# A change to a kernel

A Trainium2 kernel in raw Bass. Each change is traced through the code before it is run; then its result is given, and at the end why.

## The inputs

From the reference program:

~~~python
D_MODEL = 1024
BATCH = 1
SEQ = 256
DEPTH = 2
GRID_W = 64
CTX_LEN = 256
EPS = 1e-6
MLA_HEADS = 8
Q_LORA = 256
KV_LORA = 128
QK_NOPE = 64
QK_ROPE = 32
V_HEAD = 64
QK_HEAD = QK_NOPE + QK_ROPE
ROPE_BASE = 10000.0
Q_BLOCK = 128
FNET_GROUPS = 4
FNET_GROUP_DIM = 64
FNET_C = FNET_GROUPS * FNET_GROUP_DIM
CONV_C = 256
CONV_W = 31
N_BRANCH = 3
PEER_HEADS = 8
N_KEYS = 128
N_EXPERTS = N_KEYS * N_KEYS
D_KEY = 128
PEER_TOPK = 16
PEER_CHUNK = 128
KV_IN = KV_LORA + QK_ROPE
REST_SPLITS = [Q_LORA, Q_LORA + FNET_C, Q_LORA + FNET_C + 2 * CONV_C]
IN_COLS = KV_IN + Q_LORA + FNET_C + 2 * CONV_C + N_BRANCH * D_MODEL
HEAD_DIM = 64
N_HEADS = D_MODEL // HEAD_DIM
SWA_Q_HEADS = N_HEADS // 2
SWA_KV_HEADS = max(1, SWA_Q_HEADS // 4)
MOBA_HEADS = N_HEADS - SWA_Q_HEADS
SWA_WIDTH = SWA_Q_HEADS * HEAD_DIM
SWA_KV_WIDTH = SWA_KV_HEADS * HEAD_DIM
MOBA_WIDTH = MOBA_HEADS * HEAD_DIM
MIX_WIDTH = SWA_WIDTH + MOBA_WIDTH
SWA_WINDOW = 128
SWA_BLOCK = 128
MOBA_BLOCK = 256
def setup_inputs(seed=0):
    out = dict(first_inputs(seed))
    for name, value in second_inputs(seed + 1).items():
        if name != "x":
            out[name + "_2"] = value
    return out
def setup_inputs(seed=0):
    import zlib
    import numpy as np
    out = dict(_drawn_inputs(seed))
    spreads = {}
    factors = {'ctx': 3.669,
     'g_norm1': 6.839,
     'g_ckv': 8.0,
     'g_cq': 8.0,
     'g_qn': 8.0,
     'g_kn': 8.0,
     'b_dw': 6.181,
     'g_cln': 8.0,
     'b_cln': 8.0,
     'g_norm2': 4.405,
     'ada_b_2': 8.919,
     'mix_b_in_2': 20.298,
     'attn_sinks_2': 18.407,
     'group_gain_2': 22.096,
     'norm_pre_2': 6.517,
     'norm_post_2': 7.055}
    for name, (base, spread) in spreads.items():
        noise = np.random.default_rng([zlib.crc32(name.encode()), seed]).standard_normal(out[name].shape)
        drawn = base * np.exp(spread * noise) if base else spread * noise
        out[name] = __import__('jax').numpy.asarray(drawn.astype(out[name].dtype))
    for name, factor in factors.items():
        out[name] = (out[name] * factor).astype(out[name].dtype)
    return out
~~~

## The kernel

This version passes the check below. Parts that the changes do not touch are left out, as marked.

~~~python
import math
from collections import deque
from contextlib import contextmanager
import concourse.bass as bass
import numpy as np
from concourse import mybir
F32 = mybir.dt.float32
U32 = mybir.dt.uint32
ALU = mybir.AluOpType
ACT = mybir.ActivationFunctionType
AX = mybir.AxisListType.X
P = 128
D = 1024
KD = D // P
S = 256
# ... lines 16 to 32 left out
FIRSTS = 16
TB = 8
DFF = 2816
FCH = 256
# ... lines 37 to 40 left out
EARLY = 24
LATE_W = 384
# ... lines 43 to 47 left out
        self.sem, self.n = sem, 0
def done(eng, ins, sig):
    sig.n = sig.n + 1
    ins.then_inc(sig.sem, 1)
    eng.wait_ge(sig.sem, sig.n)
# ... lines 53 to 64 left out
class Program:
    def __init__(self, nc, a, out, scratch):
        self.nc, self.a, self.out, (self.scratch, self.kept, self.later_gates) = nc, a, out, scratch
# ... lines 68 to 110 left out
        self.psc = nc.psum_tensor("ps", [P, 8, 512], F32)
        self.ps = self.psc.__enter__()
        self.held.append(self.psc)
        self.xT = sb("xT", [P, KD, 2 * S])
        self.hT = sb("hT", [P, KD, 2 * S])
        self.ones = sb("ones", [P, P])
        self.ident = sb("ident", [P, P])
# ... lines 118 to 121 left out
        self.both = sb("both", [P, 2])
# ... lines 123 to 129 left out
    def opening(self, cols, weights, units, bias0):
        nc, a, ps, mod, xT, ident = self.nc, self.a, self.ps, self.mod, self.xT, self.ident
        cond, raw, wide, both = self.cond, self.condraw, self.wide, self.both
        first = len(self.held)
        row = [self.sb("row", [P, 512]) for _ in range(2)]
        flat = self.wring[:].rearrange("p s n -> p (s n)")
        with self.phase("condd", "turnd", "biasd", "loaded", "w0", "w1", "w2", "w3", "act_done", "cleared", "summed", "rowed", "copied",
# ... lines 137 to 146 left out
                sp.dma_start(ident[:], a["ident"]).then_inc(turnd.sem, 16)
# ... lines 148 to 181 left out
            def _(dve):
# ... lines 183 to 187 left out
                for u in range(units):
                    dve.wait_ge(turned.sem, u + 1)
                    got = ps[:, 4 + u % 4, 0:8].rearrange("p (n c) -> p n c", c=2)
# ... lines 191 to 204 left out
        nc, ps, xT, mod, mT = self.nc, self.ps, self.xT, self.mod, self.qT
# ... lines 206 to 248 left out
    def norm_act(self, act, at, rooted, scaled, normed):
        run, hT, rstd = self.nc.scalar.activation, self.hT, self.rstd
# ... lines 251 to 256 left out
    def norm_dve(self, dve, at, affd, rooted, scaled):
        v, hT, xT, rstd = self.nc.vector, self.hT, self.xT, self.rstd
# ... lines 259 to 287 left out
    def mixer(self, l, T, mods=None):
        nc, ps, a, xT, hT = self.nc, self.ps, self.a, self.xT, self.hT
        aff, rstd, mod, modraw, cols, ones, ident = self.aff, self.rstd, self.mod, self.modraw, self.cols, self.ones, self.ident
# ... lines 291 to 354 left out
        with self.phase(*names) as (
# ... lines 356 to 361 left out
            m_in = (m0, m1, m2)
# ... lines 363 to 385 left out
            def _(pe):
                mm = nc.tensor.matmul
# ... lines 388 to 718 left out
            def _(dve):
                v = nc.vector
                def own(ins):
                    done(dve, ins, ownd)
# ... lines 723 to 849 left out
    def merge(self, l, at, T, ahead, later):
        weights, place, blocks, parts = later
        width = blocks * P // parts
        modraw, cond, ones = self.modraw, self.cond, self.ones
# ... lines 854 to 857 left out
        nc, ps, hT, branch = self.nc, self.ps, self.hT, self.branch
# ... lines 859 to 862 left out
        with self.phase("w0", "w1", "full", "sig", "prod", "added", "m0", "m1", "weighted", "reduced", "kept",
                        ahead=ahead) as (block, w0, w1, full, sig, prod, added, m0, m1, weighted, reduced, kept):
            w, m_in = (w0, w1), (m0, m1)
# ... lines 866 to 927 left out
            def _(dve):
                v = nc.vector
                def part(d, s, q):
# ... lines 931 to 952 left out
    def merge_routing(self, l, weights, ahead):
        nc, ps, hT, branch, xT, mod = self.nc, self.ps, self.hT, self.branch, self.xT, self.mod
        gate, esel, ids, ident = self.gate, self.esel, self.ids, self.ident
# ... lines 956 to 1143 left out
    def route_pick(self, dve, sig, part, heads=slice(0, H1)):
# ... lines 1145 to 1164 left out
    def route_gate(self, dve, sig, exped, t, nth, heads=slice(0, H1)):
# ... lines 1166 to 1181 left out
    def scores_first(self, l, first_tile, weights, heads, ahead=None, mods=None):
        nc, ps, a, hT = self.nc, self.ps, self.a, self.hT
# ... lines 1184 to 1191 left out
        with self.phase("loaded", "w1", "full", "copied", "sfull", "first", "rest", "dve_done", "stored0", "stored1",
# ... lines 1193 to 1196 left out
            st, m_in = (st0, st1), (m0, m1, m2, m3)
# ... lines 1198 to 1335 left out
    def hybrid(self, l, mods):
        nc, ps, a, ident, wring = self.nc, self.ps, self.a, self.ident, self.wring
        G, htok, dots, wgt = self.G, self.htok, self.dots, self.wgt
        xT, hT, mod, eid, gate, esel = self.xT, self.hT, self.mod, self.eid, self.gate, self.esel
# ... lines 1340 to 1384 left out
        with self.phase("turned", "hready", "scored", "routed", "shifted", "exped",
# ... lines 1386 to 1390 left out
            m_in = (m0, m1)
# ... lines 1392 to 1397 left out
            def _(sp):
# ... lines 1399 to 1426 left out
                for e in range(NE):
# ... lines 1428 to 1430 left out
                    q, part = (e - 1) // FIRSTS - 2, (e - 1) % FIRSTS
# ... lines 1432 to 1437 left out
            def _(pe):
# ... lines 1439 to 1476 left out
                def down(e):
# ... lines 1478 to 1576 left out
            def _(dve):
# ... lines 1578 to 1624 left out
                def add(n):
# ... lines 1626 to 1636 left out
                    else:
                        ins = v.scalar_tensor_tensor(acc, v_row, wgt[:, s, j:j + 1], acc, ALU.mult, ALU.add)
# ... lines 1639 to 1689 left out
    def experts(self, l, weights):
        tiles = 2
        nc, ps, a, ident = self.nc, self.ps, self.a, self.ident
        htok, acc, junk, dots, wgt, diag = self.htok, self.acc, self.junk, self.dots, self.wgt, self.diag
        xT, hT, mod, eid, gate = self.xT, self.hT, self.mod, self.eid, self.gate
# ... lines 1695 to 1703 left out
        PARTS = [(0, slice(0, 1)), (0, slice(1, 2)), (0, slice(2, 4)), (0, slice(4, 8)), (1, slice(0, 8))]
# ... lines 1705 to 1734 left out
        with self.phase("turned", "hready", "dotted", "gelud", "weighed", "summed", "diagd", "mixed", "joined", "turned2",
# ... lines 1736 to 1742 left out
            stored = (st0, st1, st2, st3)
# ... lines 1744 to 1835 left out
            def _(act):
                def copy_h(t):
                    act.wait_ge(turned.sem, t + 1)
                    for b in range(2):
                        nc.scalar.activation(htok[:, t % 2, b * 512:(b + 1) * 512], ps[:, 6 + b, :], ACT.Copy).then_inc(hready.sem, 1)
                def copy_row(h):
                    act.wait_ge(rowfull.sem, h + 1)
                    if h >= 4:
                        act.wait_ge(stored[h % 4].sem, 16 * (h // 4))
                    nc.scalar.activation(bias_row[:, h % 4, :], ps[:, 4 + h % 2, :], ACT.Copy).then_inc(rowed.sem, 1)
                def out(h):
                    act.wait_ge(sfull.sem, h + 1)
                    nc.scalar.activation(sc[:, 2 * h:2 * h + 2, :].rearrange("p a n -> p (a n)"), ps[:, 4 + h % 2, 0:256],
                                         ACT.Copy).then_inc(first.sem, 1)
                    nc.scalar.activation(later[:, h, :], ps[:, 4 + h % 2, 256:512], ACT.Copy).then_inc(rest.sem, 1)
# ... lines 1851 to 1864 left out
                def join_first():
                    act.wait_ge(mixed.sem, pe_before(NG))
                    for b in range(2):
                        nc.scalar.activation(acc[:, 0, b * 512:(b + 1) * 512], ps[:, mixed_banks(0) + b, :], ACT.Copy).then_inc(joined.sem, 1)
                self.norm_act(act, 0, rooted, scaled, normed)
                for h in range(H1):
# ... lines 1871 to 1873 left out
                    nc.scalar.activation(qp[:, h % 2, :], ps[:, h % 4, 0:S], ACT.Copy).then_inc(copied.sem, 1)
# ... lines 1875 to 1903 left out
            def _(sp):
                sp.dma_start(slot(1), weights(1)).then_inc(w1.sem, 16)
                for G in range(ALL):
                    if G in row_at:
                        if row_at[G][0] == 0:
                            sp.wait_ge(listed.sem, len(PARTS))
# ... lines 1910 to 1912 left out
                        for h in row_at[G]:
                            sp.wait_ge(rowed.sem, h + 1)
                            sp.dma_start(self.scratch[h, 0:P * 512].rearrange("(p j) -> p j", j=512),
                                         bias_row[:, h % 4, :]).then_inc(stored[h % 4].sem, 16)
                for k in range(4):
                    sp.wait_ge(stored[k].sem, 64)
            @block.vector
            def _(dve):
# ... lines 1921 to 1935 left out
                def add_up(G):
                    t, n = G // NG, G % NG
                    o = acc[:, t % 2, :]
                    for j in range(by_dve(G)):
# ... lines 1940 to 1942 left out
                        else:
                            ins = v.scalar_tensor_tensor(o, v_of(G, j), w, o, ALU.mult, ALU.add)
# ... lines 1945 to 2008 left out
    def first_layer(self, l, both):
        nc, a = self.nc, self.a
        T = 2 * S if both else S
        hT = self.hT
# ... lines 2013 to 2023 left out
        ada = self.modulation_weights(a["ada_w"][l], 1)
# ... lines 2025 to 2046 left out
        self.hff = sb("hff", [P, 2, 2, S])
        self.sgf = sb("sgf", [P, 2, 2, S])
# ... lines 2049 to 2059 left out
        self.lsum = sb("lsum", [P, (72 - EARLY) * P])
        self.room = sb("room", [P, 6144])
    def second_block(self):
        nc, ps, a, ones, ident, cond = self.nc, self.ps, self.a, self.ones, self.ident, self.cond
        xT, hT, out, modraw = self.xT, self.hT, self.out, self.modraw
        rows, hff, sgf, cols_of, x2, yc, coef, gaterows = (
            self.rows, self.hff, self.sgf, self.cols_of, self.x2, self.yc, self.coef, self.gaterows)
        junk, stat, eps, affs, shifts, att, lsum = self.junk2, self.stat, self.eps, self.affs, self.shifts, self.att, self.lsum
        NCH, PARTS = DFF // FCH, (72 - EARLY) * P // LATE_W
        NP = 8
        wflat = self.wring[:].rearrange("p s n -> p (s n)")
        xflat = xT[:].rearrange("p k t -> p (k t)")
# ... lines 2072 to 2074 left out
        pt = xflat[:, 3072:4096].rearrange("p (s n) -> p s n", s=2)
        lslot = room[:].rearrange("p (q k n) -> p q k n", q=2, k=KD)
# ... lines 2077 to 2086 left out
        KORDER = (0, 4, 1, 5, 2, 6, 3, 7)
# ... lines 2088 to 2090 left out
        def bank(t, c):
            return ps[:, 2 * t + c, :]
        def ffn_slot(F, j):
            return (j + FLIP[F]) % 2
        def nth(F, j):
            return sum(ffn_slot(f, i) == ffn_slot(F, j) for f in range(F + 1) for i in range(NCH) if f < F or i <= j)
        def mix_slot(l, u):
            return ((1, 0, 1, 1, 0)[u] + FLIP[2 * l]) % 2
        def nth_mix(l, u):
            return sum(mix_slot(m, i) == mix_slot(l, u) for m in range(l + 1) for i in (0, 1, 2, 4) if m < l or i <= u)
        def up_slot(s, q):
# ... lines 2102 to 2107 stand in the diff
        def heads_of(j):
            return (j, j + 4) if j < 4 else (HA + 2 * (j - 4), HA + 2 * (j - 4) + 1)
        def pair(x, j):
            if j < 4:
# ... lines 2112 to 2114 left out
            b = self.bias[t]
            if j < 4:
                return b[:, 0:HA, :].rearrange("p (c j) n -> p j c n", c=2)[:, j]
            return b[:, HA + 2 * (j - 4):HA + 2 * (j - 4) + 2, :]
# ... lines 2119 to 2130 stand in the diff
                def load_gates(X):
                    if X:
                        sp.wait_ge(coefd.sem, X)
                    sp.dma_start(gaterows[:].rearrange("p a n -> p (a n)"),
                                 a["gate_rows"][X:X + 1, :].to_broadcast([P, 2 * D])).then_inc(gated.sem, 16)
                def load_rows(l):
                    sp.dma_start(rows[:], a["rows_second"][l:l + 1, :].to_broadcast([P, VW + HA])).then_inc(rowsd.sem, 16)
# ... lines 2138 to 2144 stand in the diff
                            sp.wait_ge(gu.sem, 2 * NCH * F + 2 * (j - 1))
                        elif F == 2:
                            sp.wait_ge(gu.sem, 2 * NCH * F - 2 * (1 - j))
# ... lines 2148 to 2151 left out
                        for q, src in enumerate((wg, wu)):
                            sp.dma_start(up_slot(s, q), src[:, j * FCH:(j + 1) * FCH].rearrange("(k p) n -> p k n", p=P)).then_inc(wgu[s].sem, 16)
                        if j >= 2:
                            sp.wait_ge(down.sem, (NCH - 1) * F + j - 1)
                        elif F == 2:
                            sp.wait_ge(*((down.sem, (NCH - 1) * F) if j == 0 else (yfull.sem, 12)))
                        elif f and j == 0:
                            sp.wait_ge(yfull.sem, 4 * (3 * l + 2))
                        sp.dma_start(down_slot(s), wd[j * FCH:(j + 1) * FCH, :].rearrange("(k p) n -> p k n", p=P)).then_inc(wdn[s].sem, 16)
                        if j == 0 and F == 2:
# ... lines 2162 to 2173 stand in the diff
                        sp.dma_start(proj_slot(l, u), w_all[:, :, at[u]:at[u] + W[u]]).then_inc(sig.sem, 16)
                    for u in range(2):
                        sp.wait_ge(gu.sem, 2 * NCH * (2 * l + 1) - 2 * (1 - u))
                        load(u, wm[mix_slot(l, u)])
                    sp.wait_ge(down.sem, (NCH - 1) * (2 * l + 1))
# ... lines 2179 to 2198 left out
                for i in range(4):
                    t, c = divmod(i, 2)
                    sp.wait_ge(xd.sem, 4 * 6 + i + 1)
                    sp.dma_start(out[t * P:(t + 1) * P, c * 512:(c + 1) * 512], x2[:, t, c * 512:(c + 1) * 512]).then_inc(stored.sem, 16)
                sp.wait_ge(stored.sem, 64)
            @block.gpsimd
            def _(pool):
                for l in range(2):
                    pool.wait_ge(weighted.sem, KD * PARTS * (l + 1))
                    pool.memset(kbd, 0.0).then_inc(zeroed.sem, 1)
            @block.tensor
            def _(pe):
                mm = nc.tensor.matmul
                def turn_h(E):
                    for t in range(2):
                        for g in range(2):
                            pe.wait_ge((ha, hb)[g].sem, 2 * E + t + 1)
                            for k in range(4):
                                m = nc.tensor.transpose(ps[:, 2 * g + t, k * P:(k + 1) * P],
                                                        yc[:, t, (4 * g + k) * P:(4 * g + k + 1) * P], ident[:])
# ... lines 2219 to 2247 stand in the diff
                    pe.wait_ge(hid.sem, 2 * NCH * F + 2 * j + 2)
                    for t in range(2):
                        for c in range(2):
                            for k in range(2):
                                m = mm(bank(t, c), hff[:, j % 2, k, t * P:(t + 1) * P], down_slot(s)[:, k, c * 512:(c + 1) * 512],
                                       start=j == 0 and k == 0, stop=j == NCH - 1 and k == 1)
                            if j == NCH - 1:
                                m.then_inc(yfull.sem, 1)
                    if j < NCH - 1:
                        m.then_inc(down.sem, 1)
                def gate_row(b, X, c):
                    n = (GATE_AT[X % 3] * P) + c * 512
# ... lines 2260 to 2279 stand in the diff
                    pe.wait_ge(wm[mix_slot(l, 0)].sem, 16 * nth_mix(l, 0))
                    for i, k in enumerate(KORDER):
                        wait_h(E, k)
                        for n in range(4):
                            m = mm(ps[:, 4 + n, 0:S], proj_slot(l, 0)[:, k, n * P:(n + 1) * P], hT[:, k, 0:S], start=i == 0, stop=i == KD - 1)
                            if i == KD - 1:
                                m.then_inc(full.sem, 1)
                    for j, (u, n) in enumerate(tiles):
# ... lines 2288 to 2295 left out
                        for k in range(KD):
                            m = mm(ps[:, (j + 4) % 8, 0:S], proj_slot(l, u)[:, k, n * P:(n + 1) * P], hT[:, k, 0:S], start=k == 0, stop=k == KD - 1)
                        m.then_inc(full.sem, 1)
                def project_v(l, g):
                    t, c = divmod(g, 2)
# ... lines 2301 to 2303 left out
                    for k in range(KD):
                        m = mm(ps[:, 2 + c, 0:VW // 2], hT[:, k, t * P:(t + 1) * P],
                               proj_slot(l, 4)[:, k, c * (VW // 2):(c + 1) * (VW // 2)], start=k == 0, stop=k == KD - 1)
                    m.then_inc(full.sem, 1)
                def attention(l):
                    def scores(i):
# ... lines 2310 to 2314 left out
                        mm(ps[:, 4 + i % 2, 0:2 * nk], qt[:, j, t * P:(t + 1) * P], k, start=True, stop=True).then_inc(sfull.sem, 1)
                    def turn(i):
                        blocks = 2 * (i // NP + 1)
                        pe.wait_ge(eready.sem, 32 * l + 2 * i + 2)
                        if i >= 2:
                            pe.wait_ge(tcopied.sem, 16 * l + i - 1)
                        for b in range(blocks):
                            m = nc.tensor.transpose(ps[:, 6 + i % 2, b * P:(b + 1) * P], pr[:, i % 2, b * P:(b + 1) * P], ident[:])
                        m.then_inc(tfull.sem, 1)
                    def values(i):
                        t, j = divmod(i, NP)
                        pe.wait_ge(tcopied.sem, 16 * l + i + 1)
# ... lines 2327 to 2331 left out
                        m.then_inc(ofull.sem, 1)
                    def turn_y(t):
                        pe.wait_ge(ynd.sem, 2 * (2 * l + t + 1))
                        for g in range(2):
                            for k in range(4):
                                m = nc.tensor.transpose(ps[:, 2 * t + g, k * P:(k + 1) * P], ytok[:, (4 * g + k) * P:(4 * g + k + 1) * P], ident[:])
                            m.then_inc(ytfull.sem, 1)
                    def project(t, first, last):
                        for i in range(first, last):
                            c, k = divmod(i, KD)
                            if i == 0:
                                pe.wait_ge(wod.sem, 32 * (l + 1))
                                pe.wait_ge(ytd.sem, 2 * (2 * l + t + 1))
# ... lines 2345 to 2349 left out
                    for i in range(2 * NP + 3):
# ... lines 2351 to 2358 left out
                        if i == NP + 3:
                            pe.wait_ge(coefd.sem, 3 * l + 2)
                        if i >= 3:
                            values(i - 3)
                        if i == 5:
                            pe.wait_ge(outd.sem, 17 * (l + 1))
                            gate_row(3, 3 * l + 1, 0)
                        if i == 6:
                            gate_row(2, 3 * l + 1, 1)
# ... lines 2368 to 2374 left out
                for t in range(2):
                    for g in range(2):
                        for k in range(4):
                            m = nc.tensor.transpose(ps[:, 2 * t + g, k * P:(k + 1) * P], xT[:, 4 * g + k, t * P:(t + 1) * P], ident[:])
                        m.then_inc(xin.sem, 1)
                turn_h(0)
                for l in range(2):
                    feed_forward(2 * l)
                    columns()
                    turn_h(3 * l + 1)
# ... lines 2385 to 2391 stand in the diff
                        turn_h(3)
            @block.scalar
            def _(act):
# ... lines 2395 to 2403 left out
                def square_x(E, i):
                    t, c = divmod(i, 2)
# ... lines 2406 to 2414 left out
                def half_h(E, t):
                    act.wait_ge(inv2.sem, 2 * E + t + 1)
                    run(yc[:, t, 512:D], x2[:, t, 512:D], ACT.Copy, scale=stat[:, E, 12 + t:13 + t]).then_inc(hb.sem, 1)
# ... lines 2418 to 2423 left out
                def enter(E):
# ... lines 2425 to 2434 left out
                    act.wait_ge(hfull.sem, 4 * E + 4)
                    act.wait_ge(affd.sem, E + 1)
                    both = ps[:, 0:4, :].rearrange("p (g t) (k n) -> p g k t n", t=2, k=4)
# ... lines 2438 to 2450 stand in the diff
                        act.wait_ge(tfull.sem, 16 * l + i + 1)
                        if i >= 2:
                            act.wait_ge(ofull.sem, 16 * l + i - 1)
                        run(pt[:, i % 2, 0:n], ps[:, 6 + i % 2, 0:n], ACT.Copy).then_inc(tcopied.sem, 1)
                    def group_squares(t):
                        for g in range(2):
                            act.wait_ge(yod.sem, 2 * (2 * l + t) + g + 1)
                            run(junk[:, g, :], ytok[:, g * 512:(g + 1) * 512], ACT.Square, accum_out=att[:, t, 4, g:g + 1]).then_inc(ygs.sem, 1)
                    def group_root(t):
                        act.wait_ge(ygs.sem, 2 * (2 * l + t) + 2)
                        run(att[:, t, 4, 2:4], att[:, t, 4, 0:2], ACT.Sqrt, bias=eps[:], scale=1.0 / 512).then_inc(groot.sem, 1)
                    for i in range(2 * NP):
                        t, j = divmod(i, NP)
# ... lines 2464 to 2467 left out
                        for c, h in enumerate(heads_of(j)):
                            run(pr[:, i % 2, c * nk:(c + 1) * nk], sc[:, i % 2, c * nk:(c + 1) * nk], ACT.Exp, bias=att[:, t, 0, h:h + 1], scale=-1.0,
                                accum_out=att[:, t, 1, h:h + 1]).then_inc(eready.sem, 1)
                        if j == 4:
                            act.wait_ge(sinkd.sem, 2 * l + t + 1)
                            run(att[:, t, 3, 0:HA], att[:, t, 2, 0:HA], ACT.Exp).then_inc(aux.sem, 1)
# ... lines 2474 to 2498 left out
            def _(dve):
                v = nc.vector
                def own(ins):
                    done(dve, ins, dd)
                def add_up(E, at0, to, sig):
                    done(dve, v.tensor_tensor(stat[:, E, to:to + 1], stat[:, E, at0:at0 + 1], stat[:, E, at0 + 1:at0 + 2], ALU.add), sig)
                def gate_coef(X, b, c):
                    at_c = coef[:, c * 512:(c + 1) * 512]
                    if c == 0:
                        dve.wait_ge(gated.sem, 16 * (X + 1))
                    dve.wait_ge(rowfull.sem, 2 * X + c + 1)
                    own(v.tensor_tensor(at_c, ps[:, b, :], gaterows[:, 0, c * 512:(c + 1) * 512], ALU.add))
                    ins = v.scalar_tensor_tensor(at_c, at_c, HALVES[X % 3], gaterows[:, 1, c * 512:(c + 1) * 512], ALU.mult, ALU.mult)
                    if c == 0:
                        own(ins)
                    else:
                        done(dve, ins, coefd)
# ... lines 2516 to 2549 left out
                def enter(E):
# ... lines 2551 to 2560 left out
                    for k in range(4):
                        v.tensor_scalar(hT[:, k, 0:S].rearrange("p (t n) -> p t n", t=2), both[:, 0, k], affs[:, E, k:k + 1],
                                        shifts[:, E, k:k + 1], ALU.mult, ALU.add).then_inc(outa.sem, 1)
                def early_mod(l):
                    raw, bias = modraw[:, 1 + l, 0:EARLY, 0], cols_of[l][:, B_BADA:B_BADA + EARLY]
                    own(v.tensor_tensor(shifts[:, 3 * l, :], raw[:, 0:8], bias[:, 0:8], ALU.add))
                    own(v.tensor_tensor(affs[:, 3 * l, :], raw[:, 8:16], bias[:, 8:16], ALU.add))
                    own(v.scalar_tensor_tensor(affs[:, 3 * l, :], affs[:, 3 * l, :], 1.0, cols_of[l][:, B_PRE:B_PRE + KD], ALU.add, ALU.mult))
                    own(v.tensor_tensor(shifts[:, 3 * l + 1, :], raw[:, 16:24], bias[:, 16:24], ALU.add))
                def late_scale(E, got, n):
                    cols = cols_of[E // 3]
                    own(v.tensor_tensor(affs[:, E, :], got, cols[:, B_BADA + EARLY + n:B_BADA + EARLY + n + KD], ALU.add))
                    pre = B_PRE + KD * (E % 3)
# ... lines 2574 to 2589 stand in the diff
                                dve.wait_ge(m_in[q].sem, 16 * (PARTS // 2 * l + j - 1))
                                o, x = lsum[:, part * LATE_W:(part + 1) * LATE_W], lslot[:, q]
# ... lines 2592 to 2606 stand in the diff
                        dve.wait_ge(full.sem, 17 * l + j + 1)
                        b = (j + 4) % 8
                        if j < NP:
                            v.tensor_scalar(qt[:, j, :], ps[:, b, 0:S], cols[:, B_BIN + j:B_BIN + j + 1], None, ALU.add).then_inc(outd.sem, 1)
# ... lines 2611 to 2619 left out
                def place_v(l, g):
                    t, c = divmod(g, 2)
# ... lines 2622 to 2624 left out
                def attention(l):
# ... lines 2626 to 2628 left out
                    def collect(t):
                        sums, inv = att[:, t, 1, :], att[:, t, 1, :]
                        dve.wait_ge(ofull.sem, 16 * l + NP * (t + 1))
                        dve.wait_ge(aux.sem, 2 * l + t + 1)
                        own(v.tensor_tensor(sums[:, 0:HA], sums[:, 0:HA], att[:, t, 3, 0:HA], ALU.add))
                        own(v.reciprocal(inv, sums))
                        if t:
                            dve.wait_ge(ytfull.sem, 4 * l + 2)
# ... lines 2637 to 2639 left out
                    def normalize(t):
                        r = att[:, t, 4, 2:4]
                        dve.wait_ge(groot.sem, 2 * l + t + 1)
# ... lines 2643 to 2646 left out
                    def place(t):
                        for g in range(2):
                            dve.wait_ge(ytfull.sem, 2 * (2 * l + t) + g + 1)
                            gain = cols[:, B_GG + 4 * g:B_GG + 4 * g + 4].unsqueeze(2).to_broadcast([P, 4, P])
                            v.tensor_tensor(hT[:, 4 * g:4 * g + 4, S + t * P:S + (t + 1) * P], ps[:, 2 * t + g, :].rearrange("p (k n) -> p k n", k=4),
                                            gain, ALU.mult).then_inc(ytd.sem, 1)
                    if l == 0:
                        dve.wait_ge(biasd.sem, 32)
                    for i in range(2 * NP):
# ... lines 2656 to 2660 left out
                        if i >= 2:
                            dve.wait_ge(eready.sem, 32 * l + 2 * i - 2)
                        s3 = sc[:, i % 2, 0:2 * nk].rearrange("p (c n) -> p c n", c=2)
                        low = pair(att[:, t, 0, :], j)
# ... lines 2665 to 2667 left out
                        if j < 4:
                            own(ins)
                            ins = v.scalar_tensor_tensor(low, pair(sinks, j), -1.0, low, ALU.mult, ALU.min)
# ... lines 2671 to 2684 left out
                for t in range(2):
                    for c in range(2):
                        dve.wait_ge(xin.sem, 2 * t + c + 1)
                        v.tensor_copy(x2[:, t, c * 512:(c + 1) * 512], bank(t, c)).then_inc(xd.sem, 1)
# ... lines 2689 to 2723 left out
def _constants():
# ... lines 2725 to 2728 left out
    half = ROPE // 2
# ... lines 2730 to 2817 left out
~~~

## The check

Each version is built for the chip and then run in the instruction-level simulator with its race detector on. The run must end, and the outputs must be finite and agree with the reference within bounds. A version can fail by a data race, a semaphore race, a deadlock, NaN or inf, wrong values, a read of memory that it has not written, or a refusal by the build. The simulator fills memory that was never written with NaN and refuses most reads of bytes that still belong to an earlier tile.

## Change 1, to the kernel above

~~~diff
--- before.py
+++ after.py
@@ -2102,6 +2102,16 @@
             return self.wring[:, s, q * 2048:(q + 1) * 2048].rearrange("p (k n) -> p k n", k=KD)
         def down_slot(s):
             return self.wring[:, s, 4096:6144].rearrange("p (k n) -> p k n", k=2)
+        sums = xflat[:, 0:3072].rearrange("p (i k n) -> p i k n", i=3, k=4)
+        first_of, base_of, low_of, left_of = (xflat[:, 3072 + i * S:3072 + (i + 1) * S] for i in range(4))
+        def blocks_h(t, half):
+            return hT[:, 4 * half:4 * half + 4, t * P:(t + 1) * P]
+        def combined(i):
+            return hT[:, 2 * i:2 * i + 2, S:2 * S].rearrange("p a (b n) -> p a b n", b=2)
+        def combined_k(i, k):
+            return hT[:, 2 * i + k // 2, S + k % 2 * P:S + (k % 2 + 1) * P]
+        def split(F, j):
+            return F * (NCH - 1) + j - 1
         def proj_slot(l, u):
             first = 4096 if u == 3 else 0
             return self.wring[:, mix_slot(l, u), first:first + KD * W[u]].rearrange("p (k n) -> p k n", k=KD)
@@ -2119,12 +2129,14 @@
         names = ("colsd", "biasd", "gated", "rowsd", "wgu0", "wgu1", "wd0", "wd1", "wm0", "wm1", "wmk", "wod", "m0", "m1", "weighted",
                  "gu", "silu", "hid", "down", "yfull", "ysq", "sum1", "root1", "xd", "xsq", "sum2", "root2", "inv2", "ha", "hb", "hfull",
                  "outa", "outb", "affd", "rowfull", "coefd", "colfull", "xin", "zeroed", "full", "outd", "sfull", "scd", "mready",
-                 "eready", "tfull", "tcopied", "ofull", "sinkd", "aux", "yod", "ygs", "groot", "ynd", "ytfull", "ytd", "dve_done", "stored")
+                 "eready", "tfull", "tcopied", "ofull", "sinkd", "aux", "yod", "ygs", "groot", "ynd", "ytfull", "ytd", "dve_done", "stored",
+                 "combd", "tsum", "prods", "kept", "took", "leftd", "hidtok", "turnedh")
         with self.phase(*names) as (
                 block, colsd, biasd, gated, rowsd, wgu0, wgu1, wd0, wd1, wm0, wm1, wmk, wod, m0, m1, weighted,
                 gu, silu, hid, down, yfull, ysq, sum1, root1, xd, xsq, sum2, root2, inv2, ha, hb, hfull,
                 outa, outb, affd, rowfull, coefd, colfull, xin, zeroed, full, outd, sfull, scd, mready,
-                eready, tfull, tcopied, ofull, sinkd, aux, yod, ygs, groot, ynd, ytfull, ytd, dd, stored):
+                eready, tfull, tcopied, ofull, sinkd, aux, yod, ygs, groot, ynd, ytfull, ytd, dd, stored,
+                combd, tsum, prods, kept, took, leftd, hidtok, turnedh):
             wgu, wdn, wm, m_in = (wgu0, wgu1), (wd0, wd1), (wm0, wm1), (m0, m1)
             @block.sync
             def _(sp):
@@ -2138,7 +2150,6 @@
                 def load_ffn(F):
                     l, f = divmod(F, 2)
                     wg, wu, wd = (a[n][l, f] for n in ("ffn_w_gate", "ffn_w_up", "ffn_w_down"))
-                    ada = a["ada_w"][l].rearrange("(k p) n -> p k n", p=P)
                     for j in range(NCH):
                         s = ffn_slot(F, j)
                         if j >= 2:
@@ -2162,12 +2173,6 @@
                             load_rows(l)
                         if j == 3 and F == 2:
                             load_gates(3)
-                        if f == 0 and 2 <= j < 2 + PARTS // 2:
-                            for q in range(2):
-                                part = 2 * (j - 2) + q
-                                if part >= 2:
-                                    sp.wait_ge(weighted.sem, KD * (PARTS * l + part - 1))
-                                sp.dma_start(lslot[:, q], ada[:, :, EARLY * P + part * LATE_W:EARLY * P + (part + 1) * LATE_W]).then_inc(m_in[q].sem, 16)
                 def load_mixer(l):
                     w_all = a["mix_w_in"][l].rearrange("(k p) n -> p k n", p=P)
                     def load(u, sig):
@@ -2219,29 +2224,51 @@
                             m.then_inc(hfull.sem, 1)
                 def wait_h(E, k):
                     pe.wait_ge((outa, outb)[k // 4].sem, 4 * E + k % 4 + 1)
-                def gate_up(F, j):
-                    s, b = ffn_slot(F, j), 4 + 2 * (j % 2)
+                def gate_up(F):
+                    s = ffn_slot(F, 0)
+                    pe.wait_ge(wgu[s].sem, 32 * nth(F, 0))
+                    for i, k in enumerate(KORDER):
+                        wait_h(3 * (F // 2) + 2 * (F % 2), k)
+                        for n in range(2):
+                            for q in range(2):
+                                m = mm(ps[:, 6 + n, q * S:(q + 1) * S], up_slot(s, q)[:, k, n * P:(n + 1) * P], hT[:, k, 0:S],
+                                       start=i == 0 and q == 0, stop=i == KD - 1, skip_group_check=True)
+                            if i == KD - 1:
+                                m.then_inc(gu.sem, 1)
+                def split_gate_up(F, j):
+                    s, n = ffn_slot(F, j), split(F, j)
+                    low, high = up_slot(s, 0), up_slot(s, 1)
+                    def product(bank, left, right, first):
+                        for k in range(4):
+                            m = mm(ps[:, bank, 0:S], left(k), right(k), start=first and k == 0, stop=k == 3, skip_group_check=True)
+                        return m
+                    if j == 1:
+                        if F % 2:
+                            pe.wait_ge(coefd.sem, 3 * (F // 2) + 3)
+                        pe.wait_ge(combd.sem, 4 * (F + 1))
                     pe.wait_ge(wgu[s].sem, 32 * nth(F, j))
-                    if j == 0:
-                        for i, k in enumerate(KORDER):
-                            wait_h(3 * (F // 2) + 2 * (F % 2), k)
-                            for n in range(2):
-                                for q in range(2):
-                                    m = mm(ps[:, b + n, q * S:(q + 1) * S], up_slot(s, q)[:, k, n * P:(n + 1) * P], hT[:, k, 0:S],
-                                           start=i == 0 and q == 0, stop=i == KD - 1, skip_group_check=True)
-                                if i == KD - 1:
-                                    m.then_inc(gu.sem, 1)
-                        return
-                    if j == 1 and F % 2:
-                        pe.wait_ge(coefd.sem, 3 * (F // 2) + 3)
-                    for n in range(2):
-                        if j >= 2:
-                            pe.wait_ge(hid.sem, 2 * NCH * F + 2 * (j - 2) + n + 1)
-                        for q in range(2):
-                            for k in range(KD):
-                                m = mm(ps[:, b + n, q * S:(q + 1) * S], up_slot(s, q)[:, k, n * P:(n + 1) * P], hT[:, k, 0:S],
-                                       start=k == 0, stop=k == KD - 1)
-                        m.then_inc(gu.sem, 1)
+                    product(4, lambda k: hT[:, k, 0:P], lambda k: low[:, k, :], True).then_inc(prods.sem, 1)
+                    pe.wait_ge(tsum.sem, 4 * n + 2)
+                    product(5, lambda k: combined_k(1, k), lambda k: sums[:, 1, k, :], True).then_inc(prods.sem, 1)
+                    if j == 1:
+                        pe.wait_ge(hid.sem, 2 * NCH * F + 2)
+                    product(6, lambda k: combined_k(0, k), lambda k: sums[:, 0, k, :], True).then_inc(prods.sem, 1)
+                    pe.wait_ge(tsum.sem, 4 * n + 3)
+                    pe.wait_ge(hid.sem, 2 * NCH * F + 2 * j)
+                    product(7, lambda k: combined_k(2, k), lambda k: high[:, k, :], True).then_inc(prods.sem, 1)
+                    pe.wait_ge(kept.sem, n + 1)
+                    product(4, lambda k: hT[:, 4 + k, 0:P], lambda k: low[:, 4 + k, :], False).then_inc(prods.sem, 1)
+                    pe.wait_ge(took.sem, 2 * n + 1)
+                    product(6, lambda k: combined_k(3, k), lambda k: high[:, 4 + k, :], False).then_inc(prods.sem, 1)
+                    pe.wait_ge(took.sem, 2 * n + 2)
+                    pe.wait_ge(tsum.sem, 4 * n + 4)
+                    product(7, lambda k: hT[:, 4 + k, P:2 * P], lambda k: sums[:, 2, k, :], False).then_inc(gu.sem, 2)
+                def turn_hidden(F, j):
+                    for t, x in enumerate((first_of, low_of)):
+                        pe.wait_ge(hidtok.sem, 2 * split(F, j) + t + 1)
+                        for n in range(2):
+                            m = nc.tensor.transpose(ps[:, 7, n * S + t * P:n * S + (t + 1) * P], x[:, n * P:(n + 1) * P], ident[:])
+                    m.then_inc(turnedh.sem, 1)
                 def down_(F, j):
                     s = ffn_slot(F, j)
                     pe.wait_ge(wdn[s].sem, 16 * nth(F, j))
@@ -2260,20 +2287,19 @@
                     mm(ps[:, b, :], ones[:], lsum[:, n:n + 512], start=True, stop=True).then_inc(rowfull.sem, 1)
                 def columns():
                     for i, n in enumerate((*range(8, 16), *range(24, 40))):
-                        m = mm(ps[:, 4, 2 * i:2 * i + 2], lsum[:, n * P:(n + 1) * P], ones[:, 0:2], start=True, stop=True)
+                        m = mm(ps[:, 6, 2 * i:2 * i + 2], lsum[:, n * P:(n + 1) * P], ones[:, 0:2], start=True, stop=True)
                     m.then_inc(colfull.sem, 1)
                 def feed_forward(F):
                     l, f = divmod(F, 2)
-                    gate_up(F, 0)
-                    gate_up(F, 1)
-                    down_(F, 0)
-                    for j in range(2, NCH):
-                        gate_up(F, j)
+                    gate_up(F)
+                    for j in range(1, NCH):
+                        split_gate_up(F, j)
                         down_(F, j - 1)
+                        turn_hidden(F, j)
                     if f == 0:
                         pe.wait_ge(weighted.sem, KD * PARTS * (l + 1))
                         for c in range(2):
-                            gate_row(6 + c, 3 * l, c)
+                            gate_row(4 + c, 3 * l, c)
                     down_(F, NCH - 1)
                 def projection(l):
                     E = 3 * l + 1
@@ -2385,7 +2411,7 @@
                     projection(l)
                     attention(l)
                     for c in range(2):
-                        gate_row(6 + c, 3 * l + 2, c)
+                        gate_row(4 + c, 3 * l + 2, c)
                     turn_h(3 * l + 2)
                     feed_forward(2 * l + 1)
                     if l == 0:
@@ -2438,13 +2464,30 @@
                     for k in range(4):
                         run(hT[:, 4 + k, 0:S].rearrange("p (t n) -> p t n", t=2), both[:, 1, k], ACT.Identity, bias=shifts[:, E, 4 + k:5 + k],
                             scale=affs[:, E, 4 + k:5 + k]).then_inc(outb.sem, 1)
+                def late_loads(l, j):
+                    ada = a["ada_w"][l].rearrange("(k p) n -> p k n", p=P)
+                    for q in range(2):
+                        part = 2 * (j - 2) + q
+                        if part >= 2:
+                            act.wait_ge(weighted.sem, KD * (PARTS * l + part - 1))
+                        act.dma_start(lslot[:, q], ada[:, :, EARLY * P + part * LATE_W:EARLY * P + (part + 1) * LATE_W]).then_inc(m_in[q].sem, 16)
                 def feed_forward(F):
-                    for j in range(NCH):
-                        for n in range(2):
-                            act.wait_ge(gu.sem, 2 * NCH * F + 2 * j + n + 1)
-                            if j >= 2:
-                                act.wait_ge(hid.sem, 2 * NCH * F + 2 * (j - 2) + n + 1)
-                            run(sgf[:, j % 2, n, :], ps[:, 4 + 2 * (j % 2) + n, 0:S], ACT.Silu).then_inc(silu.sem, 1)
+                    l, f = divmod(F, 2)
+                    for n in range(2):
+                        act.wait_ge(gu.sem, 2 * NCH * F + n + 1)
+                        run(sgf[:, 0, n, :], ps[:, 6 + n, 0:S], ACT.Silu).then_inc(silu.sem, 1)
+                    for j in range(1, NCH):
+                        n = split(F, j)
+                        act.wait_ge(prods.sem, 6 * n + 1)
+                        run(first_of, ps[:, 4, 0:S], ACT.Copy).then_inc(kept.sem, 1)
+                        if f == 0 and 2 <= j < 2 + PARTS // 2:
+                            late_loads(l, j)
+                        act.wait_ge(prods.sem, 6 * n + 5)
+                        run(sgf[:, j % 2, 0, :], ps[:, 4, 0:S], ACT.Silu).then_inc(silu.sem, 1)
+                        act.wait_ge(leftd.sem, n + 1)
+                        run(sgf[:, j % 2, 1, :], left_of, ACT.Silu).then_inc(silu.sem, 1)
+                        act.wait_ge(turnedh.sem, n + 1)
+                        run(hff[:, j % 2].rearrange("p n t -> p (n t)"), ps[:, 7, :], ACT.Copy).then_inc(hid.sem, 2)
                 def attention(l):
                     def copy(i):
                         n = 2 * P * (i // NP + 1)
@@ -2574,16 +2617,59 @@
                     done(dve, v.scalar_tensor_tensor(affs[:, E, :], affs[:, E, :], 1.0, cols[:, pre:pre + KD], ALU.add, ALU.mult), affd)
                 def late_mod(l):
                     dve.wait_ge(colfull.sem, l + 1)
-                    got = ps[:, 4, 0:48].rearrange("p (n c) -> p n c", c=2)[:, :, 0]
+                    got = ps[:, 6, 0:48].rearrange("p (n c) -> p n c", c=2)[:, :, 0]
                     late_scale(3 * l + 1, got[:, 0:8], 8)
                     own(v.tensor_tensor(shifts[:, 3 * l + 2, :], got[:, 8:16], cols_of[l][:, B_BADA + EARLY + 24:B_BADA + EARLY + 32], ALU.add))
                     late_scale(3 * l + 2, got[:, 16:24], 32)
+                def three_sums(F, j):
+                    s = ffn_slot(F, j)
+                    low, high = up_slot(s, 0), up_slot(s, 1)
+                    dve.wait_ge(wgu[s].sem, 32 * nth(F, j))
+                    done(dve, v.tensor_tensor(sums[:, 0], high[:, 0:4, :], low[:, 0:4, :], ALU.subtract), tsum)
+                    done(dve, v.tensor_tensor(sums[:, 1], high[:, 4:8, :], sums[:, 0], ALU.subtract), tsum)
+                    done(dve, v.tensor_tensor(high[:, 0:4, :], high[:, 4:8, :], high[:, 0:4, :], ALU.subtract), tsum)
+                def last_sum(F, j):
+                    low = up_slot(ffn_slot(F, j), 0)
+                    done(dve, v.tensor_tensor(sums[:, 2], low[:, 4:8, :], sums[:, 1], ALU.subtract), tsum)
                 def feed_forward(F):
                     l, f = divmod(F, 2)
                     if f:
                         for c in range(2):
-                            gate_coef(3 * l + 2, 6 + c, c)
-                    for j in range(NCH):
+                            gate_coef(3 * l + 2, 4 + c, c)
+                    E = 3 * l + 2 * f
+                    dve.wait_ge(outa.sem, 4 * (E + 1))
+                    dve.wait_ge(outb.sem, 4 * (E + 1))
+                    tokens = {(t, h): blocks_h(t, h).rearrange("p (a b) n -> p a b n", b=2) for t in range(2) for h in range(2)}
+                    done(dve, v.tensor_tensor(combined(0), tokens[1, 0], tokens[1, 1], ALU.add), combd)
+                    done(dve, v.tensor_tensor(combined(1), combined(0), tokens[0, 0], ALU.subtract), combd)
+                    done(dve, v.tensor_tensor(combined(2), tokens[0, 0], tokens[1, 0], ALU.subtract), combd)
+                    done(dve, v.tensor_tensor(combined(3), tokens[0, 1], combined(1), ALU.subtract), combd)
+                    three_sums(F, 1)
+                    last_sum(F, 1)
+                    for n in range(2):
+                        dve.wait_ge(silu.sem, 2 * NCH * F + n + 1)
+                        v.tensor_tensor(hff[:, 0, n, :], sgf[:, 0, n, :], ps[:, 6 + n, S:2 * S], ALU.mult).then_inc(hid.sem, 1)
+                    for j in range(1, NCH):
+                        n = split(F, j)
+                        dve.wait_ge(kept.sem, n + 1)
+                        dve.wait_ge(prods.sem, 6 * n + 2)
+                        own(v.tensor_tensor(base_of, ps[:, 5, 0:S], first_of, ALU.add))
+                        dve.wait_ge(prods.sem, 6 * n + 3)
+                        done(dve, v.tensor_tensor(low_of, ps[:, 6, 0:S], base_of, ALU.add), took)
+                        dve.wait_ge(prods.sem, 6 * n + 4)
+                        done(dve, v.tensor_tensor(low_of, ps[:, 7, 0:S], low_of, ALU.add), took)
+                        if j + 1 < NCH:
+                            three_sums(F, j + 1)
+                        dve.wait_ge(prods.sem, 6 * n + 6)
+                        own(v.tensor_tensor(first_of, ps[:, 6, 0:S], base_of, ALU.add))
+                        dve.wait_ge(silu.sem, 2 * NCH * F + 2 * j + 1)
+                        done(dve, v.tensor_tensor(first_of, sgf[:, j % 2, 0, :], first_of, ALU.mult), hidtok)
+                        dve.wait_ge(gu.sem, 2 * NCH * F + 2 * j + 2)
+                        done(dve, v.tensor_tensor(left_of, ps[:, 7, 0:S], base_of, ALU.add), leftd)
+                        if j + 1 < NCH:
+                            last_sum(F, j + 1)
+                        dve.wait_ge(silu.sem, 2 * NCH * F + 2 * j + 2)
+                        done(dve, v.tensor_tensor(low_of, sgf[:, j % 2, 1, :], low_of, ALU.mult), hidtok)
                         if f == 0 and 2 <= j < 2 + PARTS // 2:
                             for q in range(2):
                                 part = 2 * (j - 2) + q
@@ -2592,15 +2678,9 @@
                                 done(dve, v.tensor_scalar(o, x[:, 0, :], cond[:, 1, 0, 0:1], None, ALU.mult), weighted)
                                 for k in range(1, KD):
                                     done(dve, v.scalar_tensor_tensor(o, x[:, k, :], cond[:, 1, k, 0:1], o, ALU.mult, ALU.add), weighted)
-                        if j >= 2:
-                            dve.wait_ge(down.sem, (NCH - 1) * F + j - 1)
-                        for n in range(2):
-                            dve.wait_ge(silu.sem, 2 * NCH * F + 2 * j + n + 1)
-                            v.tensor_tensor(hff[:, j % 2, n, :], sgf[:, j % 2, n, :], ps[:, 4 + 2 * (j % 2) + n, S:2 * S],
-                                            ALU.mult).then_inc(hid.sem, 1)
                     if f == 0:
                         for c in range(2):
-                            gate_coef(3 * l, 6 + c, c)
+                            gate_coef(3 * l, 4 + c, c)
                 def projection(l):
                     cols = cols_of[l]
                     for j in range(NFM):
~~~

### Trace

1. The diff in order.
   - Helpers: `sums` is xflat 0:3072; `first_of`, `base_of`, `low_of` and `left_of` are 256 columns each in xflat 3072:4096. `combined` lies in hT columns S:2S, and `split` numbers the chunks.
   - Eight new semaphores: combd, tsum, prods, kept, took, leftd, hidtok, turnedh.
   - sync: the ada_w loads into `lslot` are removed.
   - PE: `gate_up` moves to banks 6 and 7, `split_gate_up` uses banks 4 to 7, and `turn_hidden` transposes into bank 7. `columns` moves to bank 6 and the gate rows to banks 4 and 5.
   - ACT: `late_loads` is added. `feed_forward` now copies bank 4, runs two Silus and copies bank 7 to hff.
   - DVE: weight sums, token sums and recombination are added, and the old product loop goes, with its `down` wait.

2. Algebra. Let A be tokens by K halves, with B11 = low[0:4], B21 = low[4:8], B12 = high[0:4], B22 = high[4:8].
   - `combined` gives S1 = A21+A22, S2 = S1-A11, S3 = A11-A21, S4 = A12-S2.
   - `sums` gives T1 = B12-B11, T2 = B22-T1 and B21-T2. high[0:4] becomes B22-B12.
   - base = A11B11 + S2T2. low_of = base + S1T1 + S3T3 = C22. Bank 6 then gains S4B22, so first_of = C12.
   - Bank 7 gains A22(B21-T2), so left_of = C21. Bank 4 ends as C11.
   - This is the Winograd form. C11 and C21 are gate and C12 and C22 are up, so the Silus take the right ones.

3. Reopened accumulation. Do the second products add onto the first? They use `start=False`. The Trainium skill's PSUM page says `last_mm` has no effect and the bits stay set until the next `first_mm` on that bank. Between the two halves no start lands on banks 4, 6 or 7 for that chunk, so each adds. The mid-group reads must be ordered with the second halves:
   - Bank 4: `kept` n+1 covers the ACT copy.
   - Bank 6: `took` 2n+1 covers the first low_of.
   - Bank 7: `took` 2n+2 covers the second.

4. Counts for F=0.
   - j=1, n=0: prods rises 1 to 6, in the order P1, P6, P5, P7, P2, P3. DVE waits for 2, 3, 4 and 6, and ACT waits for 1 and 5. These fit.
   - tsum reaches 4 before the chunk. PE waits for 2, 3 and 4.
   - gu after j=0 is 2 and after j=1 is 4. DVE waits `2 * NCH * F + 2 * j + 2` = 4.
   - Middle, j=5, n=4: prods waits run from 25 to 30 and tsum waits are 18, 19 and 20. `three_sums(F, 5)` supplies 17 to 19 during j=4, and `last_sum` supplies 20.
   - Last, j=10, n=9: prods goes to 60 and hidtok to 20. F=1, j=1 gives split = 10, which continues the sequence.

5. Can the weight sums deadlock? `three_sums(F, j + 1)` follows the second `took` of chunk j and waits on wgu. The load for chunk j+1 waits on gu of chunk j-1, which is already issued. The weighted wait in `late_loads` at j=3 needs parts 0 and 1, which DVE finishes at the end of j=2 from data already loaded. No cycle appears here.

6. Slot reuse. DVE reads low and high and writes high[0:4]. A new load waits for gu of that slot's chunk. The last product in gu follows the tsum 4n+4 wait, so DVE has finished with the slot. This is ordered.

7. hff reuse without the old `down` wait. ACT writes hff[:, j % 2] after `turnedh` n+1. `turn_hidden(F, j)` follows `down_(F, j - 1)` and the earlier `down_(F, j - 2)` on PE, and the skill's tensor page says matmuls complete in program order. The last reader of that half is finished.

8. Bank 7 across its uses in one chunk. The first product waits for `hid` 2·NCH·F+2j, which at j=2 is 4, after ACT's copy of the bank. The second product waits on `took`. Next comes `turn_hidden`:
   `pe.wait_ge(hidtok.sem, 2 * split(F, j) + t + 1)`, then a transpose into `ps[:, 7, n * S + t * P:...]`.
   Has DVE read the second product out of bank 7 by the time the t=0 transposes start?

9. DVE order for chunk j:
   - `done(dve, v.tensor_tensor(first_of, sgf[:, j % 2, 0, :], first_of, ALU.mult), hidtok)`, which makes hidtok 2n+1;
   - then the gu wait;
   - then `done(dve, v.tensor_tensor(left_of, ps[:, 7, 0:S], base_of, ALU.add), leftd)`;
   - later the low_of product, which makes hidtok 2n+2.

   For F=0, j=1 the t=0 transposes need hidtok ≥ 1. That increment comes before the bank 7 read. They write columns 0:128 and 256:384 of bank 7, while the read covers columns 0:256.

10. Does another PE wait close this? Between the gu product and the t=0 transpose stands only `down_(F, j - 1)`. It waits on wdn and on `hid` 2·NCH·F+2j, which is 2 at j=1 and was met by chunk 0. PE never waits on `leftd`; ACT does. The t=1 transposes wait for hidtok 2 and are safe, but t=0 has issued before them. The down matmuls may delay the transpose in time, yet they signal nothing that depends on the DVE read. The gu semaphore orders product before read, not read before transpose. The pair is unordered, overlaps in bytes, and lies in one bank on every quadrant. The PSUM page makes that a collision if simultaneous; if the write wins, left_of takes hidden values in place of C21.

11. Remaining places.
   - first_of is rewritten by ACT's copy at j+1 only after `turnedh`, so PE's reads are finished. low_of is rewritten after `kept`, which follows the same wait.
   - Bank 4 at j+1: PE has passed hidtok, which followed Silu's read. Bank 6 likewise, after first_of.
   - Gate rows in 4 and 5 follow hidtok of the last chunk, and F=1, j=1 waits on coefd.
   - At j=1, banks 6 and 7 wait for hid 2, after both of DVE's chunk 0 products, which themselves follow both Silus.

12. Weighing. The algebra, counts and slot traffic hold, and no cycle was found. The missing order between DVE's left_of read of bank 7 and PE's t=0 transposes exists on every schedule and recurs in every chunk from F=0, j=1. The race detector should report it first, before any value comparison.

Verdict before the run: it fails with a data race (chance of passing: 4 in 100).

### Result

The version failed with a data race.

~~~text
PsumBankConflict: PSUM bank conflict (core 0): DVE READ(ps) and the earlier PE WRITE(ps) both use PSUM bank 7, partitions 0-31, and nothing orders them: the earlier instruction is PE instruction #5336 and engine DVE is only synchronized with PE instructions through #5326.
Prior Instruction I-20121 :  PE Matmult out=[dt.float32@ps_set+3840:[[4096, 128], [1, 128]]] in=[dt.float32@ident_4_set:[[128, 128], [1, 128]], dt.float32@xT_1_set+3200:[[4096, 128], [1, 128]]] start_tensor_calc=True stop_tensor_calc=True is_transpose=True tile_size=(128, 128) tile_position=(0, 0) 
Current Instruction I-24218 : DVE TensorTensor wait:S[p13_gu]>=4 out=[dt.float32@xT_1_set+3840:[[4096, 128], [1, 256]]] in=[dt.float32@ps_set+3584:[[4096, 128], [1, 256]], dt.float32@xT_1_set+3328:[[4096, 128], [1, 256]]] op=AluOpType.add  update:S[p13_leftd]++1
~~~

## Trying a fix

Step 10 already found this: DVE's `left_of` read (I-24218, gu≥4, offset 3584, bank 7) races PE's transpose #5336, I-20121, offset 3840; DVE knows PE only through #5326. `turn_hidden` needs `leftd` n+1 before its first transpose; `hidtok` 2n+1 precedes the read.

~~~diff
--- before.py
+++ after.py
@@ -2265,4 +2265,5 @@
                     product(7, lambda k: hT[:, 4 + k, P:2 * P], lambda k: sums[:, 2, k, :], False).then_inc(gu.sem, 2)
                 def turn_hidden(F, j):
+                    pe.wait_ge(leftd.sem, split(F, j) + 1)
                     for t, x in enumerate((first_of, low_of)):
                         pe.wait_ge(hidtok.sem, 2 * split(F, j) + t + 1)
~~~

`leftd` rises once per chunk when DVE has read bank 7, so the wait for `split(F, j) + 1` puts every transpose after that read. DVE needs only `gu`, the first Silu and earlier products for it, all issued before `turn_hidden`, so no cycle appears. Banks 4, 5 and 6, the slots and the counts recount cleanly. Left-out lines and a values bound never yet reached are the remaining risks. Chance of passing: 88 in 100.

The patched version passed the check.

The pass confirms that the `leftd` wait removes the reported conflict and adds no deadlock; it proves nothing of a chip, where the patched version was not run. The patch cures the fault, and only the t=0 transposes lose their freedom to start before that read. The forecast's "DVE needs only `gu`, the first Silu and earlier products" is false: `three_sums(F, j + 1)` stands earlier and waits on `wgu`. The old `hidtok` wait depended on that load too.

## Why change 1 failed

A PE write into a PSUM bank has to follow the last read of that bank by another engine. The rule is per bank and quadrant, from the message and the PSUM page, so the n=1 transpose conflicts although its columns are disjoint from the read's.

Before the change, the next `gate_up` write into these banks waited on `hid`, which DVE's own product raised as it read the bank. A chip is exposed too: by the PSUM page, simultaneous access raises `PSUM_COLLISION` and can return wrong data, and the read is the DVE compute instruction that follows the one whose `hidtok` increment releases the t=0 transposes.

The trace in hindsight. The forecast was right. Step 8 asked the deciding question, and steps 9 and 10 answered it; the message confirms the chunk, the bank and the side.

Steps 3 to 5 hold on a recount. The patched version's pass, with only the `leftd` wait added, settles in the simulator the doubts in steps 3 and 5 to 7: the reopened accumulation, the possible cycle, and the reuse of slots and hff.

To carry over. When a PSUM bank is reused, check that some wait ahead of the next PE write counts an increment ordered after the last read of that bank, in the same quadrants, by another engine. A semaphore that marks only the transpose's input as ready does not order that read when the increment counted comes before the read, even if the columns differ.
